# A change to a kernel

A Trainium2 kernel in Tile for eight cores. Each change is traced through the code before it is run; then its result is given, and at the end why.

## The inputs

From the reference program:

~~~python
D_MODEL = 1024
BATCH = 1
SEQ = 2048
DEPTH = 2
GRID_W = 64
CTX_LEN = 256
EPS = 1e-6
GDN_QK_HEADS = 8
GDN_V_HEADS = 16
GDN_HEAD_DIM = 128
GDN_QK_W = GDN_QK_HEADS * GDN_HEAD_DIM
GDN_V_W = GDN_V_HEADS * GDN_HEAD_DIM
GDN_QKV_W = 2 * GDN_QK_W + GDN_V_W
GDN_IN_W = GDN_QKV_W + GDN_V_W + 4 * GDN_V_HEADS
GDN_CHUNK = 64
LRU_W = D_MODEL
LRU_BLOCKS = 4
LRU_BS = LRU_W // LRU_BLOCKS
RG_C = 8.0
CONV_W = 4
CONV_LEFT = 2
N_GDN = (DEPTH + 1) // 2
N_LRU = DEPTH // 2
kernel_name = "hybrid_gdn_rglru_prefix_dit"
~~~

The reference program's inputs, by name, type and shape, before any split over the cores:

~~~text
x: bfloat16 [1, 2048, 1024]
c: bfloat16 [1, 1024]
ctx: bfloat16 [1, 256, 1024]
c_ctx: bfloat16 [1024]
mod_w: bfloat16 [2, 1024, 3072]
mod_b: bfloat16 [2, 3072]
norm_g: bfloat16 [2, 1024]
gdn_w_in: bfloat16 [1, 1024, 6208]
gdn_conv: bfloat16 [1, 4, 4096]
gdn_a_log: bfloat16 [1, 2, 16]
gdn_dt_bias: bfloat16 [1, 2, 16]
gdn_norm_g: bfloat16 [1, 128]
gdn_w_out: bfloat16 [1, 2048, 1024]
lru_w_in: bfloat16 [1, 1024, 2048]
lru_conv_w: bfloat16 [1, 4, 1024]
lru_conv_b: bfloat16 [1, 1024]
lru_w_r: bfloat16 [1, 2, 4, 256, 256]
lru_b_r: bfloat16 [1, 2, 1024]
lru_w_i: bfloat16 [1, 2, 4, 256, 256]
lru_b_i: bfloat16 [1, 2, 1024]
lru_lambda: bfloat16 [1, 2, 1024]
lru_w_out: bfloat16 [1, 1024, 1024]
final_g: bfloat16 [1024]
~~~

## The kernel

This version passes the check below. Parts that the changes do not touch are left out, as marked.

~~~python
import numpy as np
import ml_dtypes
import concourse.bass as bass
from concourse import mybir
BF = mybir.dt.bfloat16
F = mybir.dt.float32
ACT = mybir.ActivationFunctionType
OP = mybir.AluOpType
ALL = ("core_a", "core_b", "hbm")
RG = [list(range(8))]
EPS = 1e-6
NCH = 18
HALO = 259
OWN = 294
def input_shard_spec():
    return {"mod_w": (None, None, ALL), "mod_b": (None, ALL)}
NQB = 2
def _bwd_chunk(n):
    return 1 - n if n < 2 else 19 - n
def _rev(t, a, b):
    return t[:, b : (a - 1 if a else None) : -1]
def kernel(tc, ins, outs):
    nc = tc.nc
    PS = bass.MemoryType.PSUM
    bf = ml_dtypes.bfloat16
    out_dram = outs[0][0]
    pid = nc.sync.partition_id()
    r = np.arange(128)
    eye = np.eye(128)
    mneg = np.zeros((128, 4, 128))
    mneg[:, 0:2] = np.where(r[None, :] >= r[:, None], 0.0, -30000.0)[:, None]
    mneg[:, 2:4] = np.where(r[None, :] <= r[:, None], 0.0, -30000.0)[:, None]
    off = np.where((r[:, None] // 32) != (r[None, :] // 32), 1.0, 0.0)
    ndiag = -(1.0 - eye)
    esel3 = np.zeros((128, 36))
# ... lines 36 to 40 left out
    i16 = np.tile(np.eye(16).reshape(1, 256), (128, 1))
# ... lines 42 to 55 left out
    cp = es.enter_context(tc.tile_pool(name="const", bufs=1))
    psA = es.enter_context(tc.tile_pool(name="psA", bufs=5, space=PS))
    psS = es.enter_context(tc.tile_pool(name="psS", bufs=3, space=PS))
    def PA(dt=F, n=512):
        return psA.tile([128, n], dt, name="pa", tag="pa")
    def PG():
        return psA.tile([128, 4, 128], F, name="pg", tag="pa")
    def PSq():
        return psS.tile([128, 4, 128], F, name="pq", tag="pq")
    cbt = cp.tile([128, cb.shape[1]], BF, name="cbt")
    IDN = cbt[:, 0:128]
    MNEG = cbt[:, 128:640].rearrange("p (a b) -> p a b", a=4)
    OFF = cbt[:, 640:768]
    NDIAG = cbt[:, 768:896]
    E3 = cbt[:, 896:932]
    E2 = cbt[:, 932:968]
    cft = cp.tile([128, 256], F, name="cft")
    TRIF, TRIB = cft[:, 0:128], cft[:, 128:256]
    I16 = cbt[:, 968:1224].rearrange("p (a b) -> p a b", a=16)
    OFF16 = cbt[:, 1224:1352]
    ones_f = cp.tile([128, 128], F, name="ones_f")
    nc.vector.memset(ones_f[:], 1.0)
    ones_b = cp.tile([128, 128], BF, name="ones_b")
    nc.vector.memset(ones_b[:], 1.0)
    epst = cp.tile([128, 1], F, name="epst")
    nc.vector.memset(epst[:], EPS)
    onec = cp.tile([128, 1], F, name="onec")
    nc.vector.memset(onec[:], 1.0)
    eps_on = cp.tile([128, 1], F, name="eps_on")
    nc.vector.memset(eps_on[:], 512.0 * EPS * 4.0 * EPS)
    powc = cp.tile([128, 18], F, name="powc")
    nc.gpsimd.memset(powc[:], -0.5)
    powh = cp.tile([128, 18], F, name="powh")
    nc.gpsimd.memset(powh[:], 0.5)
    P0 = cp.tile([128, 128], BF, name="P0")
    P1 = cp.tile([128, 128], BF, name="P1")
    P2 = cp.tile([128, 128], BF, name="P2")
    nc.vector.memset(P0[:], 0.0)
    nc.gpsimd.memset(P1[0:32, :], 0.0)
    nc.gpsimd.memset(P2[:], 0.0)
    def rows(src):
        return src.rearrange("a (b p) -> (a b) p", p=128)
    nc.scalar.dma_start(out=P0[0:8, :], in_=rows(ins["c"][:]))
# ... lines 99 to 102 left out
    Pm = cp.tile([128, 256], F, name="Pm")
    Pc = cp.tile([128, 128], F, name="Pc")
# ... lines 105 to 107 left out
    kk_p = es.enter_context(tc.tile_pool(name="kk", bufs=1))
    o_acc = kk_p.tile([128, NCH, 2, 128], BF, name="o_acc", tag="kA")
    zs = kk_p.tile([128, 2, NCH * 128], BF, name="zs", tag="kB")
    qT = kk_p.tile([128, NCH, 128], BF, name="qT", tag="kC")
    xT = kk_p.tile([128, 8, OWN], BF, name="xT")
    g4 = kk_p.tile([128, NCH, 4], F, name="g4")
    lw = es.enter_context(tc.tile_pool(name="lw", bufs=1))
    es1 = ExitStack()
    gp = es1.enter_context(tc.tile_pool(name="gdn", bufs=1))
    kvt = gp.tile([128, NCH, 3, 128], BF, name="kvt")
    ktok = kvt[:, :, 0, :]
    vtok = kvt[:, :, 1:3, :]
    kkf = gp.tile([128, NCH, 128], BF, name="kkf")
    kk16 = gp.tile([128, NCH, 128], BF, name="kk16")
    kko = gp.tile([128, NCH, 128], BF, name="kko")
    kqs = gp.tile([128, NCH, 128], BF, name="kqs")
    rk2 = gp.tile([128, NCH], F, name="rk2")
    qbd = []
    for i in range(NQB):
        t = gp.tile([128, 16, 2, 128], BF, name=f"qbd{i}")
        nc.gpsimd.memset(t[:], 0.0)
        qbd.append(t)
    Sst = [gp.tile([128, 4, 128], BF, name=f"S{i}") for i in range(2)]
    nc.vector.memset(Sst[0][:], 0.0)
    gcT3 = gp.tile([128, 2, 128], BF, name="gcT3")
    nsT3 = gp.tile([128, 2, 128], BF, name="nsT3")
    egT = gp.tile([128, 128], BF, name="egT")
    neg_eg = gp.tile([128, NCH, 4], F, name="neg_eg")
    kds = gp.tile([128, NCH, 4], F, name="kds")
    glx = gp.tile([128, NCH, 4], F, name="glx")
    es2 = ExitStack()
    wp = es2.enter_context(tc.tile_pool(name="win", bufs=1, side="right"))
    Wg = lw.tile([128, 8, 768], BF, name="Wg", tag="Wg")
    Wab = wp.tile([128, 8, 64], BF, name="Wab")
    irk = wp.tile([128, NCH], F, name="irk")
    Wsel = wp.tile([128, 8, 4, 2], BF, name="Wsel")
    win = ins["gdn_w_in"][0].rearrange("(k p) c -> p k c", p=128)
    hT = lw.tile([128, 8, NCH * 128], BF, name="hT", tag="big")
    diag0 = wp.tile([128, 4, 4, 128], BF, name="diag0")
    es3 = ExitStack()
    xp = es3.enter_context(tc.tile_pool(name="xp", bufs=3))
    xl = ins["x"][0].rearrange("(n p) d -> p n d", p=128)
    xts = {}
    def load_x(c0, nb):
        xt = xp.tile([128, 4, 1024], BF, name="xt", tag="xt")
        src = ins["ctx"][0].rearrange("(n p) d -> p n d", p=128) if c0 == 0 else xl[:, c0 - 2 : c0 - 2 + nb]
        nc.sync.dma_start(out=xt[:, 0:nb], in_=src)
        xts[c0] = xt
    modws = []
    for l in range(2):
        modw = xp.tile([128, 8, 384], BF, name=f"modw{l}", bufs=1)
# ... lines 159 to 162 left out
    sct = cp.tile([128, 16], F, name="sct")
    nc.scalar.activation(sct[:], Pc[:, 0:16], ACT.Tanh, scale=0.5)
    sc2 = cp.tile([128, 16], F, name="sc2")
    nc.vector.scalar_tensor_tensor(sc2[:], sct[:], 1.0, Pc[:, 0:16], OP.add, OP.mult)
    scb = cp.tile([128, 8, 2], BF, name="scb")
# ... lines 168 to 176 left out
    mymod = cp.tile([128, 3, 2, 2], F, name="mymod")
    mb = Pc[:, 16:22].rearrange("p (l t) -> p t l", l=2).unsqueeze(3).broadcast_to([128, 3, 2, 2])
    mmi = nc.vector.tensor_tensor(mymod[:], pmod[:, 0:12].rearrange("p (t l v) -> p t l v", t=3, l=2), mb, OP.add)
    modall = cp.tile([128, 8, 12], F, name="modall")
    mymod_f = mymod[:].rearrange("p t l v -> p (t l v)")
    with tc.collective(replica_groups=RG, shared_outs=[modall[:]], sems=1) as cc:
        (recv,) = cc.sems
        inc = cc.remote_dma_broadcast_einops(modall[:], mymod_f, remote_sem=recv, repeat="R p f -> S p R f")
        cc.wait_inc(recv, inc, acquire=[modall[:]])
    with tc.issue_after(mmi.ins):
        nc.vector.memset(Wg[:, :, 0:1], 0.0)
# ... lines 188 to 206 left out
    owt = cp.tile([128, 34], F, name="owt")
    nc.sync.dma_start(out=owt[:], in_=own_d[bass.ds(pid, 1), :].broadcast_to([128, 34]))
    dtb = cp.tile([128, 4], BF, name="dtb")
    alg = cp.tile([128, 4], BF, name="alg")
# ... lines 211 to 213 left out
    MOD = modall[:].rearrange("p R (t q) -> p (R t) q", t=3)
    Gm = cp.tile([128, 8, 4], F, name="Gm")
# ... lines 216 to 218 left out
    def SHIFT(l, v, m):
        return MOD[:, m, 2 * l + v : 2 * l + v + 1]
    def SCALE(l, v, m):
        return Gm[:, m, 2 * l + v : 2 * l + v + 1]
    def GATE(l, v, m):
        return MOD[:, 16 + m, 2 * l + v : 2 * l + v + 1]
    def param_T(i, P):
        pt = PA(BF, 1024)
        nc.tensor.transpose(pt[:, 0:128], P[:], IDN)
        nc.vector.tensor_copy(Pm[:, i * 128 : i * 128 + 128], pt[:, 0:128])
    ssq = wp.tile([128, NCH], F, name="ssq")
    rst = wp.tile([128, NCH], F, name="rst")
    jp = es3.enter_context(tc.tile_pool(name="junk", bufs=1))
    rp = es2.enter_context(tc.tile_pool(name="raw", bufs=2, side="right"))
    def hblk(blk):
# ... lines 234 to 238 left out
        for c in blk:
            if c % 2 == 0:
                jk = jp.tile([128, 1024], BF, name="jk")
                nc.scalar.activation(jk[:], xt[:, c - c0], ACT.Square, accum_out=ssq[:, c : c + 1])
            else:
                jk = jp.tile([128, 1024], BF, name="jk2")
# ... lines 245 to 263 left out
    def inproj(chunks, early=False):
        def PI(dt=F, n=512):
            if early:
                return psS.tile([128, n], dt, name="pi", tag="pq")
            return PA(dt, n)
# ... lines 269 to 273 left out
        raw = rp.tile([128, 4, 387], BF, name="raw")
# ... lines 275 to 285 left out
        vT = rp.tile([128, 2, 384], BF, name="vT")
        kT = rp.tile([128, 3, 128], BF, name="kT")
        for m in (1, 2, 3, 0):
# ... lines 289 to 291 left out
            th = rp.tile([128, 384], BF, name="th")
# ... lines 293 to 301 left out
        for i, c in enumerate(chunks):
# ... lines 303 to 306 left out
            jk = rp.tile([128, 128], BF, name="jks")
            sk = rp.tile([128, 1], F, name="sk")
# ... lines 309 to 323 left out
    def zproj(chunks):
        c0, n = chunks[0], len(chunks) * 128
        t0 = c0 * 128
        for m in range(2):
            ps = PA()
            for k in range(8):
                nc.tensor.matmul(ps[:, 0:n], lhsT=Wg[:, k, 512 + m * 128 : 640 + m * 128], rhs=hT[:, k, t0 : t0 + n], start=(k == 0), stop=(k == 7))
            th = rp.tile([128, 384], BF, name="th")
            tanhs.append(nc.scalar.activation(th[:, 0:n], ps[:, 0:n], ACT.Tanh, scale=0.5))
            nc.vector.scalar_tensor_tensor(zs[:, m, t0 : t0 + n], th[:, 0:n], 1.0, ps[:, 0:n], OP.add, OP.mult)
            nc.vector.tensor_scalar(zs[:, m, t0 : t0 + n], zs[:, m, t0 : t0 + n], ngh[:], None, OP.mult)
            yield
    Ds = {}
    GN = ((0, 2), (2, 4), (6, 4), (10, 4), (14, 4))
# ... lines 338 to 342 left out
    def d_free(g):
        return g < 3 or (GN[g - 3][0] + GN[g - 3][1] - 1) in s0_done
    def both(a, b):
        la = lb = True
        while la or lb:
            la = la and next(a, "end") != "end"
            lb = lb and next(b, "end") != "end"
            yield
    def dpart(g):
# ... lines 352 to 354 left out
        D = dp.tile([128, 4, 4, 128], BF, name="D", bufs=3)
# ... lines 356 to 366 left out
    def vpart(g):
        n0, G = GN[g]
        D = Ds[g]
        vdf = dp.tile([128, 4, G, 32], BF, name="vdf", tag="vdf")
        vdb = dp.tile([128, 2, G, 32], BF, name="vdb", tag="vdb")
# ... lines 372 to 379 left out
        A = 4 * G
        scr1 = nc.dram_tensor(f"scr1_{g}", [A, 4, 32, 32], BF)
        scr2 = nc.dram_tensor(f"scr2_{g}", [8, A, 2, 16, 16], BF)
# ... lines 383 to 385 left out
        NB = 8 * A
        xin = dp.tile([128, 16, 16], BF, name="xin")
# ... lines 388 to 392 left out
    def back(g, eng):
        xin, scr2 = xins[g]
        NB = 32 * GN[g][1]
        X = dp.tile([128, 16, 16], F, name="X")
        tmp = dp.tile([128, 16, 16], F, name="tmp")
# ... lines 398 to 404 left out
        xo = dp.tile([128, 2, 16, 16], BF, name="xo")
        hb = NB // 2
        XT = X[:].rearrange("p a b -> p b a")
# ... lines 408 to 414 left out
    def group_a(g, eng):
        yield from dpart(g)
        yield from vpart(g)
        yield from back(g, eng)
    def idle(k):
        for _ in range(k):
            yield
    def until(f):
        while not f():
            yield
    v_done = set()
    def mark(g):
        v_done.add(g)
        yield
    def back2(g):
        yield from back(g, nc.gpsimd)
    def group_b(g):
        A = 4 * GN[g][1]
        qb = qbd[g % NQB]
        for i in range(8):
            q = slice(16 * i, 16 * i + 16)
            nc.sync.dma_start(out=qb[q, 0:A].rearrange("p a m c -> p (a m) c")[:, :, q], in_=scrs[g][i].rearrange("a m r c -> r (a m) c"))
    def pair(t, n):
        a, b = n, _bwd_chunk(n)
        st = b - a
        e = b + (1 if st > 0 else -1)
        return t[:, a : (e if e >= 0 else None) : st]
    def step(g, n):
        n0, G = GN[g]
        i = n - n0
        D = Ds[g]
        cf, cb_ = n, _bwd_chunk(n)
        ch = (cf, cf, cb_, cb_)
        u, jn = n // 9, (n % 9) * 4
        qb = qbd[g % NQB]
        Q16 = qb[:, i : 4 * G : G, 0, :]
        T16 = qb[:, i : 4 * G : G, 1, :]
        def d4(t):
            return t.rearrange("p (d h) c -> p d h c", d=2)
        def b4(t):
            return pair(t, n).unsqueeze(2).broadcast_to([128, 2, 2, 128])
        Ot = sq.tile([128, 4, 128], BF, name="Ot")
        Vo = sq.tile([128, 4, 128], BF, name="Vo")
        Pt = sq.tile([128, 4, 128], BF, name="Pt", bufs=3)
        nc.vector.tensor_tensor(d4(Ot[:]), d4(D[:, i]), b4(kk16), OP.mult)
        nc.vector.tensor_tensor(d4(Vo[:]), d4(D[:, i]), b4(kko), OP.mult)
        (nc.gpsimd if n >= 10 else nc.vector).tensor_tensor(d4(Pt[:]), d4(D[:, i]), b4(kqs), OP.mult)
        yield
# ... lines 463 to 465 left out
        zt = sq.tile([128, 4, 128], BF, name="zt")
        nc.scalar.copy(zt[:], pz[:])
        Ke = sq.tile([128, 4, 128], BF, name="Ke")
        nc.gpsimd.tensor_tensor(d4(Ke[:]), b4(ktok), neg_eg[:, n].rearrange("p (d h) -> p d h", d=2).unsqueeze(3).broadcast_to([128, 2, 2, 128]), OP.mult)
# ... lines 470 to 473 left out
        for s in range(4):
            nc.tensor.matmul(pz2[:, s, :], lhsT=Q16[:, s, :], rhs=zt[:, s], start=(s == 0 and n < 6), stop=True, skip_group_check=True)
        QT = sq.tile([128, 4, 128], BF, name="QT")
        if n >= 6:
            nc.scalar.copy(QT[:], pz2[:])
        else:
            nc.vector.tensor_tensor(QT[:], pz2[:], T16, OP.add)
        pz3 = PG()
        for s in range(4):
            nc.tensor.matmul(pz3[:, s, :], lhsT=zt[:, s], rhs=Q16[:, s, :], start=(s == 0), stop=True, skip_group_check=True)
        Qd = sq.tile([128, 4, 128], BF, name="Qd")
        nc.vector.tensor_tensor(Qd[:], pz3[:], Q16, OP.add)
        kds2 = sq.tile([128, 4], F, name="kds2")
        nc.vector.tensor_tensor(kds2[:].rearrange("p (d h) -> p d h", d=2), kds[:, n].rearrange("p (d h) -> p d h", d=2), pair(rk2, n).unsqueeze(2).broadcast_to([128, 2, 2]), OP.mult)
        Kd = sq.tile([128, 4, 128], BF, name="Kd", bufs=3)
        nc.gpsimd.tensor_tensor(d4(Kd[:]), b4(ktok), kds2[:].rearrange("p (d h) -> p d h", d=2).unsqueeze(3).broadcast_to([128, 2, 2, 128]), OP.mult)
        yield
        ebc = sq.tile([128, 4, 128], BF, name="ebc")
        nc.sync.dma_start(out=ebc[:].rearrange("p s t -> p (s t)"), in_=eg_d[n : n + 1].rearrange("n s t -> n (s t)").broadcast_to([128, 512]))
        py = PG()
        for s in range(4):
            nc.tensor.matmul(py[:, s, :], lhsT=Vo[:, s], rhs=QT[:, s, :], start=(s == 0), stop=True, skip_group_check=True)
        yt = sq.tile([128, 4, 128], BF, name="yt")
        nc.scalar.copy(yt[:], py[:])
        yield
        cur = [Qd[:, s, :] for s in range(4)]
        for it in range(3):
            pq = PG()
            Qn = sq.tile([128, 4, 128], BF, name="Qn", tag="Qn", bufs=4)
            pe_add = it < (0 if n < 6 else 1 if n < 10 else 2)
            if pe_add:
                nc.tensor.matmul(pq[:], lhsT=IDN, rhs=Qd[:], start=True, stop=False, skip_group_check=True)
            for s in range(4):
                nc.tensor.matmul(pq[:, s, :], lhsT=yt[:, s], rhs=cur[s], start=(s == 0 and not pe_add), stop=True, skip_group_check=True)
            if pe_add:
                nc.scalar.copy(Qn[:], pq[:])
            else:
                nc.vector.tensor_tensor(Qn[:], pq[:], Qd[:], OP.add)
            cur = [Qn[:, s] for s in range(4)]
            yield
        pw = PG()
        for s in range(4):
            nc.tensor.matmul(pw[:, s, :], lhsT=Ke[:, s], rhs=cur[s], start=(s == 0), stop=True, skip_group_check=True)
        wT = sq.tile([128, 4, 128], BF, name="wT")
        nc.scalar.copy(wT[:], pw[:])
        qd = sq.tile([128, 4, 128], BF, name="qd")
        nc.vector.tensor_tensor(d4(qd[:]), d4(ebc[:]), b4(qT), OP.mult)
        yield
        S0, S1 = Sst[n % 2], Sst[(n + 1) % 2]
# ... lines 523 to 527 left out
        ysb = sq.tile([128, 4, 128], BF, name="ysb")
# ... lines 529 to 548 left out
    def onorm(ca, cb2):
        sel = slice(ca, cb2 + 1, cb2 - ca)
        oq = fp.tile([128, 2, 2, 128], BF, name="oq")
        nc.vector.tensor_tensor(oq[:], o_acc[:, sel], o_acc[:, sel], OP.mult)
        q2 = fp.tile([128, 2, 128], BF, name="q2")
        nc.scalar.activation(q2[:], qT[:, sel, :], ACT.Square, scale=0.256)
        yield
        pn = PG()
        nc.tensor.matmul(pn[:], lhsT=ones_b[:], rhs=oq[:].rearrange("p a h t -> p (a h) t"), start=True, stop=False, skip_group_check=True)
        for c in range(2):
            nc.tensor.matmul(pn[:, 2 * c : 2 * c + 2], lhsT=ones_b[:], rhs=q2[:, c : c + 1, :].broadcast_to([128, 2, 128]), start=False, stop=True, skip_group_check=True)
        rs = fp.tile([128, 2, 2, 128], F, name="rs")
        rsf = rs[:].rearrange("p a h t -> p (a h) t")
        with tc.issue_after(pre6.ins):
            nc.scalar.activation(rsf, pn[:], ACT.Ln, bias=eps_on[:], scale=1.0 / 128)
        rsb = fp.tile([128, 2, 2, 128], BF, name="rsb")
        nc.scalar.activation(rsb[:], rs[:], ACT.Exp, scale=-0.5)
        yield
        fo = rsb
        nc.vector.tensor_tensor(fo[:], o_acc[:, sel], rsb[:], OP.mult)
        yield
        for a, c in enumerate((ca, cb2)):
            for h in range(2):
                zc = zs[:, h, c * 128 : c * 128 + 128]
                if c < 2:
                    dst = sendb[:, 4 * c : 4 * c + 4, h, HALO + 2 : HALO + 34]
                    nc.gpsimd.tensor_tensor(dst, fo[:, a, h].rearrange("p (S t) -> p S t", S=4), zc.rearrange("p (S t) -> p S t", S=4), OP.mult)
                else:
                    r0 = 2 * (c - 2)
                    dst = sendb[:, :, h, 2:258].rearrange("p S (c r) -> p S c r", r=32)[:, :, :, r0 : r0 + 2]
                    eng = nc.gpsimd if (h == 0 and a == 0) else nc.vector
                    eng.tensor_tensor(dst, fo[:, a, h].rearrange("p (r S c) -> p S c r", r=2, S=8), zc.rearrange("p (r S c) -> p S c r", r=2, S=8), OP.mult)
    def run(g):
        for _ in g:
            pass
    def mix(a, b, ra=1, rb=1):
        live = [True, True]
        while any(live):
            for q, (g, r_) in enumerate(((a, ra), (b, rb))):
                for _ in range(r_):
                    if live[q] and next(g, "end") == "end":
                        live[q] = False
    def chain(*gs):
        for g in gs:
            yield from g
    pab = PA()
    pab_first = [True]
    def gate_mm(blk):
        for c in blk:
            for k in range(8):
                nc.tensor.matmul(pab[:, c * 8 : c * 8 + 8], lhsT=hT[:, k, c * 128 : c * 128 + 128], rhs=Wsel[:, k].rearrange("p g c -> p (g c)"), start=pab_first[0], stop=(k == 7), skip_group_check=True)
                pab_first[0] = False
    run(hblk([0, 1]))
    run(hblk([2, 3, 4, 5]))
    param_T(1, P2)
    ngh = cp.tile([128, 1], F, name="ngh")
# ... lines 605 to 620 left out
    gt = es3.enter_context(tc.tile_pool(name="gates", bufs=1))
    bias8 = gt.tile([128, 2, 2, 2], F, name="bias8")
    nc.vector.memset(bias8[:], 0.0)
    nc.vector.tensor_copy(bias8[:, :, 0, :], dtb[:].rearrange("p (d h) -> p d h", d=2))
    coef8 = gt.tile([128, 2, 2, 2], F, name="coef8")
# ... lines 626 to 629 left out
    sgn8 = gt.tile([128, 2, 2, 2], F, name="sgn8")
    nc.vector.memset(sgn8[:], 1.0)
    nc.vector.memset(sgn8[:, :, 1, :], -1.0)
    def f8(t):
        return t[:].rearrange("p a b c -> p (a b c)").unsqueeze(1).broadcast_to([128, NCH, 8])
    zz = gt.tile([128, NCH, 8], F, name="zz")
    nc.vector.tensor_tensor(zz[:], pab[:, 0 : NCH * 8].rearrange("p (c e) -> p c e", e=8), f8(sgn8), OP.mult)
    nc.vector.tensor_tensor(zz[:], zz[:], f8(bias8), OP.add)
    az = gt.tile([128, NCH, 8], F, name="az")
    nc.vector.scalar_tensor_tensor(az[:], zz[:], -1.0, zz[:], OP.mult, OP.min)
    ez = gt.tile([128, NCH, 8], F, name="ez")
    with tc.issue_after(preg.ins):
        nc.scalar.activation(ez[:], az[:], ACT.Exp)
    lamn = gt.tile([128, 16], F, name="lamn")
    LAM = Pm[:, 104:120]
# ... lines 645 to 647 left out
    lz = gt.tile([128, NCH, 8], F, name="lz")
    nc.scalar.activation(lz[:], ez[:], ACT.Ln, bias=onec[:])
    sp4 = cp.tile([128, 16], F, name="sp4")
    nc.scalar.activation(sp4[:], lamn[:], ACT.Ln, bias=onec[:])
    lmx = gt.tile([128, 16], F, name="lmx")
    nc.vector.tensor_scalar(lmx[:], LAM, -1.0, 0.0, OP.mult, OP.max)
    nc.vector.tensor_tensor(sp4[:], sp4[:], lmx[:], OP.add)
    nsp4 = cp.tile([128, 16], F, name="nsp4")
# ... lines 656 to 659 left out
    lbs = gt.tile([128, NCH, 4], F, name="lbs")
    for kd, dst in ((0, g4), (1, lbs)):
        src = lz[:].rearrange("p c (d k h) -> p c d k h", d=2, k=2)
# ... lines 663 to 669 left out
    gcs = gt.tile([128, NCH * 4], F, name="gcs")
    nc.vector.tensor_copy(gcs[:], pcs[:, 0:72])
    gtot = gt.tile([128, NCH * 4], F, name="gtot")
    nc.vector.tensor_copy(gtot[:], pcs[:, 72:144])
    lbf = lbs[:].rearrange("p n s -> p (n s)")
    nsv = gt.tile([128, NCH * 4], F, name="nsv")
    nc.vector.tensor_tensor(nsv[:], lbf, gcs[:], OP.subtract)
    kdt = gt.tile([128, NCH * 4], F, name="kdt")
    nc.vector.tensor_tensor(kdt[:], nsv[:], gtot[:], OP.add)
    egt = gt.tile([128, NCH * 4], F, name="egt")
# ... lines 680 to 683 left out
    def split_T(srcf, parts, dstT):
        st = gt.tile([128, 2, parts, 36], BF, name="spl", tag="spl", bufs=2)
        cur = srcf
        for i in range(parts):
            s3 = cur.rearrange("p (u c) -> p u c", u=2)
            nc.vector.tensor_copy(st[:, :, i, :], s3)
            if i + 1 < parts:
                nx = gt.tile([128, NCH * 4], F, name="nx", tag="nx", bufs=2)
                nc.vector.tensor_tensor(nx[:].rearrange("p (u c) -> p u c", u=2), s3, st[:, :, i, :], OP.subtract)
                cur = nx[:]
        K = parts * 36
# ... lines 695 to 700 left out
    egb = gt.tile([128, NCH * 4], BF, name="egb")
# ... lines 702 to 705 left out
    eg_d = nc.dram_tensor("eg_d", [NCH, 4, 128], BF)
    nc.sync.dma_start(out=eg_d[:].rearrange("n s t -> (n s) t"), in_=egT[0:72, :])
    es3.close()
    dp = es1.enter_context(tc.tile_pool(name="dp", bufs=2, reuse_waits="tile"))
    sq = es1.enter_context(tc.tile_pool(name="seq", bufs=2, reuse_waits="tile"))
    mix(group_a(0, nc.gpsimd), inproj([16, 17], True), 1, 2)
    run(inproj([4, 5], True))
    run(inproj([14, 15], True))
    run(dpart(1))
    run(vpart(1))
    with tc.issue_after(xin_dma[1].ins):
        group_b(0)
    mix(inproj([6, 7], True), chain(idle(4), back(1, nc.gpsimd)))
    group_b(1)
    mix(inproj([12, 13], True), dpart(2), 2, 1)
    ip_done = []
    def tail():
        yield from inproj([8, 9])
        yield from inproj([10, 11])
        ip_done.append(1)
        fillers.append(chain(vpart(2), dpart(3), vpart(3), idle(2), back2(2), back2(3), until(lambda: 4 in v_done), back2(4)))
        fillers.append(chain(idle(8), dpart(4), vpart(4), idle(6), mark(4)))
        for blk in zall:
            yield from zproj(blk)
    def ctx_halo():
        for h in range(2):
            nc.vector.tensor_copy(sendb[:, 1:8, h, HALO : HALO + 2], sendb[:, 0:7, h, HALO + 32 : HALO + 34])
            nc.gpsimd.tensor_copy(sendb[:, 0:7, h, HALO + 34 : HALO + 35], sendb[:, 1:8, h, HALO + 2 : HALO + 3])
        yield
    def xtrans():
        for m in range(8):
            pt = PA(BF, 1024)
            sl = slice(m * 128, m * 128 + 128)
            nc.tensor.transpose(pt[:, 0:128], xo_t[:, 0, sl], IDN)
            nc.tensor.transpose(pt[:, 128:256], xo_t[:, 1, sl], IDN)
            nc.tensor.transpose(pt[:, 256:294], xo_t[0:38, 2, sl], IDN[0:38, 0:38])
            nc.any.tensor_copy(xT[:, m, 2:258], pt[:, 0:256])
            nc.any.tensor_copy(xT[:, m, 0:2], pt[:, 256:258])
            nc.any.tensor_copy(xT[:, m, 258:294], pt[:, 258:294])
            yield
    def wload():
# ... lines 747 to 749 left out
        for k in range(4):
            nc.gpsimd.dma_start(out=Wo0[:, 4 * k : 4 * k + 4], in_=wo0_d[:, 4 * k : 4 * k + 4])
            yield
        xcr = ins["x"][0].rearrange("(r c) d -> c r d", c=64)
        for c in range(8):
            nc.sync.dma_start(out=xo_t[32 * (c % 4) : 32 * (c % 4) + 32, c // 4, :], in_=xcr[bass.ds(pid * 8 + c, 1), :, :].rearrange("a r d -> (a r) d"))
            if c % 2 == 1:
                yield
        nc.sync.dma_start(out=xo_t[0:2, 2, :], in_=xcr[bass.ds((pid * 8 + 63) % 64, 1), 30:32, :].rearrange("a r d -> (a r) d"))
        nc.sync.dma_start(out=xo_t[2:3, 2, :], in_=xcr[bass.ds((pid * 8 + 8) % 64, 1), 0:1, :].rearrange("a r d -> (a r) d"))
        cx = ins["ctx"][0]
        nc.sync.dma_start(out=xo_t[3:5, 2, :], in_=cx[bass.ds((pid * 32 + 254) % 256, 2), :])
        nc.sync.dma_start(out=xo_t[5:37, 2, :], in_=cx[bass.ds(pid * 32, 32), :])
        nc.sync.dma_start(out=xo_t[37:38, 2, :], in_=cx[bass.ds((pid * 32 + 32) % 256, 1), :])
        for _ in range(6):
            yield
        yield from xtrans()
    grp = {n: g for g, (n0, G) in enumerate(GN) for n in range(n0, n0 + G)}
    live = []
    tick = 0
    nstep = 0
    z = tail()
    zdone = False
    norms = []
    b_want = []
    b_done = {0, 1}
    fillers = []
    while nstep < 18 or live or norms or fillers:
        if nstep < 18 and tick % 4 == 0 and grp[nstep] in b_done:
            live.append([nstep, step(grp[nstep], nstep), 0])
            nstep += 1
        for L in list(live):
            n = L[0]
            if next(L[1], "end") == "end":
                live.remove(L)
                if n >= 10:
                    norms.append(onorm(_bwd_chunk(n), n))
                continue
            L[2] += 1
            if L[2] == 1:
                s0_done.add(n)
            if L[2] == 3 and n == 1:
                b_want.append(2)
            if L[2] == 3 and n in (5, 9):
                b_want.append(grp[n] + 2)
        while b_want and b_want[0] in a_fin:
            b_done.add(b_want[0])
            group_b(b_want.pop(0))
        for _ in range(0 if zdone else (4 if not ip_done else tick % 2)):
            if next(z, "end") == "end":
                zdone = True
                es2.close()
                Wo0 = lw.tile([128, 16, 1024], BF, name="Wo0", tag="big")
                es4 = ExitStack()
                op = es4.enter_context(tc.tile_pool(name="own", bufs=1, reuse_waits="tile"))
                xo_t = lw.tile([128, 3, 1024], BF, name="xo_t", tag="Wg")
                sendb = op.tile([128, 8, 2, OWN], BF, name="sendb")
                for h in range(2):
                    nc.gpsimd.memset(sendb[:, 0:1, h, 0:2], 0.0)
                    nc.gpsimd.memset(sendb[:, 7:8, h, 258:259], 0.0)
                    nc.gpsimd.memset(sendb[:, 0:1, h, HALO : HALO + 2], 0.0)
                    nc.gpsimd.memset(sendb[:, 7:8, h, HALO + 34 : HALO + 35], 0.0)
                fp = es4.enter_context(tc.tile_pool(name="fin", bufs=2, reuse_waits="tile"))
                with tc.issue_after(tanhs[-1].ins):
                    pre6 = nc.scalar.preload_act_table_set("natural_log_exp_and_others")
                fillers.append(chain(onorm(0, 1), ctx_halo()))
                fillers.append(wload())
                break
        for q in (fillers, norms):
            for g in list(q[:3]):
                if next(g, "end") == "end":
                    q.remove(g)
        tick += 1
    for h in range(2):
        lasth = nc.vector.tensor_copy(sendb[:, 1:8, h, 0:2], sendb[:, 0:7, h, 256:258])
        nc.scalar.copy(sendb[:, 0:7, h, 258:259], sendb[:, 1:8, h, 2:3])
    rcv = lw.tile([128, 8, 2 * OWN], BF, name="rcv", tag="Wg")
    sb3 = sendb[:].rearrange("p S h t -> p S (h t)")
    with tc.collective(replica_groups=RG, shared_outs=[rcv[:]], sems=1) as cc:
        (recv,) = cc.sems
        inc = cc.remote_dma_broadcast_einops(rcv[:], sb3, remote_sem=recv, rearrange="R p S f -> S p R f")
        trig = [q for q in nc.cur_bb.bb.instructions if "Remote" in type(q).__name__ or "Remote" in str(getattr(q, "opcode", ""))][-1]
        cc.wait_inc(recv, inc, acquire=[rcv[:]])
    es4.close()
    es1.close()
    lw2 = es.enter_context(tc.tile_pool(name="lw2", bufs=1, reuse_waits="tile"))
    Wi1 = lw2.tile([128, 8, 2048], BF, name="Wi1", tag="Wi1")
    wi1_d = ins["lru_w_in"][0].rearrange("(k p) c -> p k c", p=128)
    Wri = lw2.tile([128, 2, 2, 4, 2, 256], BF, name="Wri")
    Wo1 = lw2.tile([128, 8, 1024], BF, name="Wo1")
    gbc = lw2.tile([128, 1024], BF, name="gbc")
    with tc.issue_after(trig):
        for h in range(2):
            nc.gpsimd.dma_start(out=Wi1[:, :, 1024 * h : 1024 * h + 1024], in_=wi1_d[:, :, 1024 * h : 1024 * h + 1024])
# ... lines 844 to 847 left out
        nc.gpsimd.dma_start(out=Wo1[:], in_=ins["lru_w_out"][0].rearrange("(k p) c -> p k c", p=128))
        nc.gpsimd.dma_start(out=gbc[:], in_=ins["final_g"][:].unsqueeze(0).broadcast_to([128, 1024]))
    diag1 = lw2.tile([128, 8, 4, 128], BF, name="diag1")
    for m in range(8):
        for j in range(4):
            nc.vector.tensor_scalar(diag1[:, m, j, :], IDN, Pm[:, 32 + j * 8 + m : 33 + j * 8 + m], None, OP.mult)
    hp = es.enter_context(tc.tile_pool(name="hp", bufs=1, reuse_waits="tile"))
    f1 = es.enter_context(tc.tile_pool(name="f1", bufs=2, reuse_waits="tile"))
    x1T = kk_p.tile([128, 8, OWN], F, name="x1T", tag="kA")
    x1q = hp.tile([128, 8, OWN], BF, name="x1q", tag="u4")
    for m in range(8):
        ps = PA()
        for k in range(16):
            nc.tensor.matmul(ps[:, 0:OWN], lhsT=Wo0[:, k, m * 128 : m * 128 + 128], rhs=rcv[:, k // 2, (k % 2) * OWN : (k % 2) * OWN + OWN], start=(k == 0), stop=(k == 15))
        nc.vector.scalar_tensor_tensor(x1T[:, m, 0:HALO], ps[:, 0:HALO], GATE(0, 0, m), xT[:, m, 0:HALO], OP.mult, OP.add)
        nc.vector.scalar_tensor_tensor(x1T[:, m, HALO:OWN], ps[:, HALO:OWN], GATE(0, 1, m), xT[:, m, HALO:OWN], OP.mult, OP.add)
        nc.scalar.activation(x1q[:, m], x1T[:, m], ACT.Square)
    pn = PG()
    pnf = pn[:].rearrange("p a b -> p (a b)")
    for m in range(8):
        nc.tensor.matmul(pnf[:, 0:OWN], lhsT=ones_b[:], rhs=x1q[:, m], start=(m == 0), stop=(m == 7))
    rs1 = hp.tile([128, OWN], F, name="rs1")
    nc.scalar.activation(rs1[:], pnf[:, 0:OWN], ACT.Ln, bias=epst[:], scale=1.0 / 1024)
    nc.scalar.activation(rs1[:], rs1[:], ACT.Exp, scale=-0.5)
    h1 = hp.tile([128, 8, OWN], BF, name="h1")
    for m in range(8):
        nc.vector.tensor_tensor(h1[:, m], x1T[:, m], rs1[:], OP.mult)
        nc.scalar.activation(h1[:, m, 0:HALO], h1[:, m, 0:HALO], ACT.Identity, bias=SHIFT(1, 0, m), scale=SCALE(1, 0, m))
        nc.vector.tensor_scalar(h1[:, m, HALO:OWN], h1[:, m, HALO:OWN], SCALE(1, 1, m), SHIFT(1, 1, m), OP.mult, OP.add)
    xb = hp.tile([128, 8, OWN], BF, name="xb")
    xc = kk_p.tile([128, 8, 288], BF, name="xc", tag="kC")
    hbr = cp.tile([128, 32], F, name="hbr")
    nc.vector.tensor_scalar(hbr[:], Pm[:, 72:104], 0.5, None, OP.mult)
    gp2 = es.enter_context(tc.tile_pool(name="gp2", bufs=2, reuse_waits="tile"))
    avbv = lw.tile([128, 2, 2, 8, 288], F, name="avbv", tag="big")
# ... lines 883 to 885 left out
    thi = kk_p.tile([128, 2, 8, 288], BF, name="thi", tag="kB")
    rsum = cp.tile([128, 2, 2, 8], F, name="rsum")
# ... lines 888 to 905 left out
    def gpart(nblk):
        for m in (2 * nblk, 2 * nblk + 1):
            mo = m % 2
            for d in range(2):
                e = d * 8 + m
                for gate in range(2):
# ... lines 912 to 915 left out
                    if gate == 0:
                        thr = gp2.tile([128, 288], F, name="thr", bufs=3)
# ... lines 918 to 923 left out
                a2 = gp2.tile([128, 288], F, name="a2")
# ... lines 925 to 927 left out
    gz = hp.tile([128, 8, 256], BF, name="gz", tag="u3")
    def zpart(m):
        ps = PSq().rearrange("p a b -> p (a b)")
        for k in range(8):
            nc.tensor.matmul(ps[:, 0:256], lhsT=Wi1[:, k, 1024 + m * 128 : 1152 + m * 128], rhs=h1[:, k, 2:258], start=(k == 0), stop=(k == 7))
        th = f1.tile([128, 256], F, name="th1")
        lasts.append(nc.scalar.activation(th[:], ps[:, 0:256], ACT.Tanh, scale=0.5))
        nc.vector.tensor_scalar(th[:], th[:], 0.25, 0.25, OP.mult, OP.add)
        nc.vector.tensor_tensor(gz[:, m], th[:], ps[:, 0:256], OP.mult)
# ... lines 937 to 947 left out
    summ = hp.tile([128, 2, 2, 8, 2], F, name="summ")
# ... lines 949 to 952 left out
    hv = lw2.tile([128, 2, 8, 288], F, name="hv", tag="Wi1")
# ... lines 954 to 967 left out
    sall = hp.tile([128, 8, 64], F, name="sall")
    sf = summ[:].rearrange("p d s m a -> p (d s m a)")
    with tc.collective(replica_groups=RG, shared_outs=[sall[:]], sems=1) as cc:
        (recv,) = cc.sems
        inc = cc.remote_dma_broadcast_einops(sall[:], sf, remote_sem=recv, repeat="R p f -> S p R f")
        cc.wait_inc(recv, inc, acquire=[sall[:]])
    sv = sall[:].rearrange("p R (d s m a) -> p d a m s R", d=2, s=2, m=8)
    hin = hp.tile([128, 2, 8], F, name="hin")
    for d in range(2):
        Aq = gp2.tile([128, 8, 2, 8], F, name="Aq")
        Hq = gp2.tile([128, 8, 2, 8], F, name="Hq")
# ... lines 979 to 983 left out
        st = gp2.tile([128, 8, 16], F, name="st")
        nc.vector.tensor_tensor_scan(st[:].rearrange("p m s -> p (m s)"), Aq[:].rearrange("p m s R -> p (m s R)"), Hq[:].rearrange("p m s R -> p (m s R)"), 0.0, OP.mult, OP.add)
        oh = owt[:, 2 + 16 * d : 18 + 16 * d].unsqueeze(1).broadcast_to([128, 8, 16])
        nc.vector.tensor_tensor(st[:], st[:], oh, OP.mult)
        nc.vector.tensor_reduce(hin[:, d, :], st[:], mybir.AxisListType.X, OP.add)
    for d in range(2):
        e = 0 if d == 0 else 255
        t1 = gp2.tile([128, 8], F, name="t1")
        nc.vector.tensor_tensor(t1[:], av[:, d, :, e], hin[:, d, :], OP.mult)
        nc.vector.tensor_tensor(bv[:, d, :, e], bv[:, d, :, e], t1[:], OP.add)
    yv = hp.tile([128, 8, 256], BF, name="yv")
    for m in range(8):
# ... lines 996 to 998 left out
        nc.gpsimd.tensor_tensor(yv[:, m], hv[:, 0, m, 0:256], gz[:, m], OP.mult)
    ov = out_dram.rearrange("(r R t c) d -> t c r R d", R=8, t=2, c=4)
    fallb = lw.tile([128, 2, 8, 1024], BF, name="fallb", tag="big")
    pos = [PA() for _ in range(4)]
    for k in range(8):
        for m in range(8):
            nc.tensor.matmul(pos[m // 2][:, (m % 2) * 256 : (m % 2) * 256 + 256], lhsT=Wo1[:, k, m * 128 : m * 128 + 128], rhs=yv[:, k], start=(k == 0 and m % 2 == 0), stop=(k == 7), skip_group_check=True)
    for t in range(2):
        x2b = hp.tile([128, 8, 128], BF, name=f"x2b{t}")
        x2q = hp.tile([128, 8, 128], BF, name=f"x2q{t}")
        for m in range(8):
            o0 = (m % 2) * 256 + t * 128
            nc.vector.scalar_tensor_tensor(x2b[:, m], pos[m // 2][:, o0 : o0 + 128], GATE(1, 0, m), x1T[:, m, 2 + t * 128 : 130 + t * 128], OP.mult, OP.add)
            if m % 4 == 3:
                nc.scalar.activation(x2q[:, m - 3 : m + 1], x2b[:, m - 3 : m + 1], ACT.Square)
# ... lines 1014 to 1016 left out
        rs2 = hp.tile([128, 1], F, name=f"rs2{t}")
        nc.vector.tensor_scalar(rs2[:], pn[:, 0, 0:1], 1.0 / 1024, EPS, OP.mult, OP.add)
        nc.gpsimd.tensor_tensor(rs2[:], rs2[:], powc[:, 0:1], OP.pow)
        pt = psS.tile([128, 1024], BF, name="ptf", tag="pq")
        for m in range(8):
            nc.tensor.transpose(pt[:, m * 128 : m * 128 + 128], x2b[:, m], IDN)
        fin = hp.tile([128, 1024], BF, name=f"fin{t}")
        nc.vector.scalar_tensor_tensor(fin[:], pt[:], rs2[:], gbc[:], OP.mult, OP.mult)
        fall = fallb[:, t]
        with tc.collective(replica_groups=RG, shared_outs=[fall], sems=1) as cc:
            (recv,) = cc.sems
            inc = cc.remote_dma_broadcast_einops(fall, fin[:], remote_sem=recv, repeat="R p f -> S p R f")
            cc.wait_inc(recv, inc, acquire=[fall])
        for c in range(4):
            (nc.sync if c % 2 == 0 else nc.scalar).dma_start(out=ov[t, c], in_=fall[32 * c : 32 * c + 32])
    es.close()
~~~

## The check

Each version is built for the chip and then run in the instruction-level simulator with its race detector on. The run must end, and the outputs must be finite and agree with the reference within bounds. A version can fail by a data race, a semaphore race, a deadlock, NaN or inf, wrong values, a read of memory that it has not written, or a refusal by the build. The simulator fills memory that was never written with NaN and refuses most reads of bytes that still belong to an earlier tile. Tile gives a tile its slot at its first write; tiles of one tag take their slots in the order in which the code first writes them, while other ready work may be reordered; a deadlock over slots is found when the kernel is built.

## Change 1, to the kernel above

~~~diff
--- before.py
+++ after.py
@@ -1,6 +1,7 @@
 import numpy as np
 import ml_dtypes
 import concourse.bass as bass
+from concourse.replica_groups import get_cc_xor_peer_info
 from concourse import mybir
 BF = mybir.dt.bfloat16
 F = mybir.dt.float32
@@ -12,6 +13,9 @@
 NCH = 18
 HALO = 259
 OWN = 294
+N1 = 192
+N2 = OWN - N1
+H2 = 67
 def input_shard_spec():
     return {"mod_w": (None, None, ALL), "mod_b": (None, ALL)}
 NQB = 2
@@ -455,18 +459,14 @@
             return pair(t, n).unsqueeze(2).broadcast_to([128, 2, 2, 128])
         Ot = sq.tile([128, 4, 128], BF, name="Ot")
         Vo = sq.tile([128, 4, 128], BF, name="Vo")
-        Pt = sq.tile([128, 4, 128], BF, name="Pt", bufs=3)
         nc.vector.tensor_tensor(d4(Ot[:]), d4(D[:, i]), b4(kk16), OP.mult)
         nc.vector.tensor_tensor(d4(Vo[:]), d4(D[:, i]), b4(kko), OP.mult)
-        (nc.gpsimd if n >= 10 else nc.vector).tensor_tensor(d4(Pt[:]), d4(D[:, i]), b4(kqs), OP.mult)
         yield
         pz = PG()
         for s in range(4):
             nc.tensor.matmul(pz[:, s, :], lhsT=Ot[:, s], rhs=T16[:, s, :], start=(s == 0), stop=True, skip_group_check=True)
         zt = sq.tile([128, 4, 128], BF, name="zt")
         nc.scalar.copy(zt[:], pz[:])
-        Ke = sq.tile([128, 4, 128], BF, name="Ke")
-        nc.gpsimd.tensor_tensor(d4(Ke[:]), b4(ktok), neg_eg[:, n].rearrange("p (d h) -> p d h", d=2).unsqueeze(3).broadcast_to([128, 2, 2, 128]), OP.mult)
         yield
         pz2 = PG()
         if n >= 6:
@@ -483,10 +483,6 @@
             nc.tensor.matmul(pz3[:, s, :], lhsT=zt[:, s], rhs=Q16[:, s, :], start=(s == 0), stop=True, skip_group_check=True)
         Qd = sq.tile([128, 4, 128], BF, name="Qd")
         nc.vector.tensor_tensor(Qd[:], pz3[:], Q16, OP.add)
-        kds2 = sq.tile([128, 4], F, name="kds2")
-        nc.vector.tensor_tensor(kds2[:].rearrange("p (d h) -> p d h", d=2), kds[:, n].rearrange("p (d h) -> p d h", d=2), pair(rk2, n).unsqueeze(2).broadcast_to([128, 2, 2]), OP.mult)
-        Kd = sq.tile([128, 4, 128], BF, name="Kd", bufs=3)
-        nc.gpsimd.tensor_tensor(d4(Kd[:]), b4(ktok), kds2[:].rearrange("p (d h) -> p d h", d=2).unsqueeze(3).broadcast_to([128, 2, 2, 128]), OP.mult)
         yield
         ebc = sq.tile([128, 4, 128], BF, name="ebc")
         nc.sync.dma_start(out=ebc[:].rearrange("p s t -> p (s t)"), in_=eg_d[n : n + 1].rearrange("n s t -> n (s t)").broadcast_to([128, 512]))
@@ -498,6 +494,17 @@
         yield
         cur = [Qd[:, s, :] for s in range(4)]
         for it in range(3):
+            if it == 0:
+                Ke = sq.tile([128, 4, 128], BF, name="Ke")
+                nc.gpsimd.tensor_tensor(d4(Ke[:]), b4(ktok), neg_eg[:, n].rearrange("p (d h) -> p d h", d=2).unsqueeze(3).broadcast_to([128, 2, 2, 128]), OP.mult)
+            elif it == 1:
+                kds2 = sq.tile([128, 4], F, name="kds2")
+                nc.vector.tensor_tensor(kds2[:].rearrange("p (d h) -> p d h", d=2), kds[:, n].rearrange("p (d h) -> p d h", d=2), pair(rk2, n).unsqueeze(2).broadcast_to([128, 2, 2]), OP.mult)
+                Kd = sq.tile([128, 4, 128], BF, name="Kd")
+                nc.gpsimd.tensor_tensor(d4(Kd[:]), b4(ktok), kds2[:].rearrange("p (d h) -> p d h", d=2).unsqueeze(3).broadcast_to([128, 2, 2, 128]), OP.mult)
+            else:
+                Pt = sq.tile([128, 4, 128], BF, name="Pt")
+                (nc.gpsimd if n >= 10 else nc.vector).tensor_tensor(d4(Pt[:]), d4(D[:, i]), b4(kqs), OP.mult)
             pq = PG()
             Qn = sq.tile([128, 4, 128], BF, name="Qn", tag="Qn", bufs=4)
             pe_add = it < (0 if n < 6 else 1 if n < 10 else 2)
@@ -571,11 +578,15 @@
             for h in range(2):
                 zc = zs[:, h, c * 128 : c * 128 + 128]
                 if c < 2:
-                    dst = sendb[:, 4 * c : 4 * c + 4, h, HALO + 2 : HALO + 34]
+                    dst = sendb2[:, 4 * c : 4 * c + 4, h, H2 + 2 : H2 + 34]
                     nc.gpsimd.tensor_tensor(dst, fo[:, a, h].rearrange("p (S t) -> p S t", S=4), zc.rearrange("p (S t) -> p S t", S=4), OP.mult)
                 else:
                     r0 = 2 * (c - 2)
-                    dst = sendb[:, :, h, 2:258].rearrange("p S (c r) -> p S c r", r=32)[:, :, :, r0 : r0 + 2]
+                    if 4 <= r0 < 28:
+                        dst = sendb1[:, :, h].rearrange("p S (c r) -> p S c r", r=24)[:, :, :, r0 - 4 : r0 - 2]
+                    else:
+                        r8 = r0 if r0 < 4 else r0 - 24
+                        dst = sendb2[:, :, h, 2:66].rearrange("p S (c r) -> p S c r", r=8)[:, :, :, r8 : r8 + 2]
                     eng = nc.gpsimd if (h == 0 and a == 0) else nc.vector
                     eng.tensor_tensor(dst, fo[:, a, h].rearrange("p (r S c) -> p S c r", r=2, S=8), zc.rearrange("p (r S c) -> p S c r", r=2, S=8), OP.mult)
     def run(g):
@@ -729,8 +740,8 @@
             yield from zproj(blk)
     def ctx_halo():
         for h in range(2):
-            nc.vector.tensor_copy(sendb[:, 1:8, h, HALO : HALO + 2], sendb[:, 0:7, h, HALO + 32 : HALO + 34])
-            nc.gpsimd.tensor_copy(sendb[:, 0:7, h, HALO + 34 : HALO + 35], sendb[:, 1:8, h, HALO + 2 : HALO + 3])
+            nc.vector.tensor_copy(sendb2[:, 1:8, h, H2 : H2 + 2], sendb2[:, 0:7, h, H2 + 32 : H2 + 34])
+            nc.gpsimd.tensor_copy(sendb2[:, 0:7, h, H2 + 34 : H2 + 35], sendb2[:, 1:8, h, H2 + 2 : H2 + 3])
         yield
     def xtrans():
         for m in range(8):
@@ -764,6 +775,23 @@
         for _ in range(6):
             yield
         yield from xtrans()
+    def exchange(src, n, o0):
+        dst = rcv[:, o0 : o0 + 16 * n].rearrange("p (S f) -> p S f", S=8)
+        with tc.collective(replica_groups=RG, shared_outs=[dst], sems=1) as cc:
+            (recv,) = cc.sems
+            inc = cc.remote_dma_broadcast_einops(dst, src[:].rearrange("p S h t -> p S (h t)"), remote_sem=recv, rearrange="R p S f -> S p R f")
+            cc.wait_inc(recv, inc, acquire=[dst])
+    def oproj(m, n, o0):
+        ps = PA()
+        for k in range(16):
+            nc.tensor.matmul(ps[:, 0:n], lhsT=Wo0[:, k, m * 128 : m * 128 + 128], rhs=rcv[:, o0 + k * n : o0 + k * n + n], start=(k == 0), stop=(k == 15))
+        return ps
+    def oproj1():
+        for m in range(8):
+            ps = oproj(m, N1, 0)
+            xv = xT[:, m, 2:258].rearrange("p (c r) -> p c r", r=32)[:, :, 4:28]
+            nc.vector.scalar_tensor_tensor(xv, ps[:, 0:N1].rearrange("p (c r) -> p c r", r=24), GATE(0, 0, m), xv, OP.mult, OP.add)
+            yield
     grp = {n: g for g, (n0, G) in enumerate(GN) for n in range(n0, n0 + G)}
     live = []
     tick = 0
@@ -774,8 +802,9 @@
     b_want = []
     b_done = {0, 1}
     fillers = []
-    while nstep < 18 or live or norms or fillers:
-        if nstep < 18 and tick % 4 == 0 and grp[nstep] in b_done:
+    rcv = None
+    while nstep < 18 or live or norms or len(fillers) > 1:
+        if nstep < 18 and tick % 3 == 0 and grp[nstep] in b_done:
             live.append([nstep, step(grp[nstep], nstep), 0])
             nstep += 1
         for L in list(live):
@@ -783,10 +812,10 @@
             if next(L[1], "end") == "end":
                 live.remove(L)
                 if n >= 10:
-                    norms.append(onorm(_bwd_chunk(n), n))
+                    norms.append(chain(onorm(_bwd_chunk(n), n), mark(100 + n)))
                 continue
             L[2] += 1
-            if L[2] == 1:
+            if L[2] == 7:
                 s0_done.add(n)
             if L[2] == 3 and n == 1:
                 b_want.append(2)
@@ -803,12 +832,13 @@
                 es4 = ExitStack()
                 op = es4.enter_context(tc.tile_pool(name="own", bufs=1, reuse_waits="tile"))
                 xo_t = lw.tile([128, 3, 1024], BF, name="xo_t", tag="Wg")
-                sendb = op.tile([128, 8, 2, OWN], BF, name="sendb")
+                sendb1 = op.tile([128, 8, 2, N1], BF, name="sendb1")
+                sendb2 = op.tile([128, 8, 2, N2], BF, name="sendb2")
                 for h in range(2):
-                    nc.gpsimd.memset(sendb[:, 0:1, h, 0:2], 0.0)
-                    nc.gpsimd.memset(sendb[:, 7:8, h, 258:259], 0.0)
-                    nc.gpsimd.memset(sendb[:, 0:1, h, HALO : HALO + 2], 0.0)
-                    nc.gpsimd.memset(sendb[:, 7:8, h, HALO + 34 : HALO + 35], 0.0)
+                    nc.gpsimd.memset(sendb2[:, 0:1, h, 0:2], 0.0)
+                    nc.gpsimd.memset(sendb2[:, 7:8, h, 66:67], 0.0)
+                    nc.gpsimd.memset(sendb2[:, 0:1, h, H2 : H2 + 2], 0.0)
+                    nc.gpsimd.memset(sendb2[:, 7:8, h, H2 + 34 : H2 + 35], 0.0)
                 fp = es4.enter_context(tc.tile_pool(name="fin", bufs=2, reuse_waits="tile"))
                 with tc.issue_after(tanhs[-1].ins):
                     pre6 = nc.scalar.preload_act_table_set("natural_log_exp_and_others")
@@ -819,17 +849,19 @@
             for g in list(q[:3]):
                 if next(g, "end") == "end":
                     q.remove(g)
+        if 115 in v_done:
+            v_done.remove(115)
+            rcv = lw.tile([128, 16 * OWN], BF, name="rcv", tag="Wg")
+            exchange(sendb1, N1, 0)
+            fillers.append(chain(idle(5), oproj1()))
         tick += 1
     for h in range(2):
-        lasth = nc.vector.tensor_copy(sendb[:, 1:8, h, 0:2], sendb[:, 0:7, h, 256:258])
-        nc.scalar.copy(sendb[:, 0:7, h, 258:259], sendb[:, 1:8, h, 2:3])
-    rcv = lw.tile([128, 8, 2 * OWN], BF, name="rcv", tag="Wg")
-    sb3 = sendb[:].rearrange("p S h t -> p S (h t)")
-    with tc.collective(replica_groups=RG, shared_outs=[rcv[:]], sems=1) as cc:
-        (recv,) = cc.sems
-        inc = cc.remote_dma_broadcast_einops(rcv[:], sb3, remote_sem=recv, rearrange="R p S f -> S p R f")
-        trig = [q for q in nc.cur_bb.bb.instructions if "Remote" in type(q).__name__ or "Remote" in str(getattr(q, "opcode", ""))][-1]
-        cc.wait_inc(recv, inc, acquire=[rcv[:]])
+        nc.vector.tensor_copy(sendb2[:, 1:8, h, 0:2], sendb2[:, 0:7, h, 64:66])
+        nc.scalar.copy(sendb2[:, 0:7, h, 66:67], sendb2[:, 1:8, h, 2:3])
+    exchange(sendb2, N2, 16 * N1)
+    trig = [q for q in nc.cur_bb.bb.instructions if "Remote" in type(q).__name__ or "Remote" in str(getattr(q, "opcode", ""))][-1]
+    while fillers:
+        run(fillers.pop(0))
     es4.close()
     es1.close()
     lw2 = es.enter_context(tc.tile_pool(name="lw2", bufs=1, reuse_waits="tile"))
@@ -853,14 +885,15 @@
             nc.vector.tensor_scalar(diag1[:, m, j, :], IDN, Pm[:, 32 + j * 8 + m : 33 + j * 8 + m], None, OP.mult)
     hp = es.enter_context(tc.tile_pool(name="hp", bufs=1, reuse_waits="tile"))
     f1 = es.enter_context(tc.tile_pool(name="f1", bufs=2, reuse_waits="tile"))
-    x1T = kk_p.tile([128, 8, OWN], F, name="x1T", tag="kA")
+    x1T = xT
     x1q = hp.tile([128, 8, OWN], BF, name="x1q", tag="u4")
     for m in range(8):
-        ps = PA()
-        for k in range(16):
-            nc.tensor.matmul(ps[:, 0:OWN], lhsT=Wo0[:, k, m * 128 : m * 128 + 128], rhs=rcv[:, k // 2, (k % 2) * OWN : (k % 2) * OWN + OWN], start=(k == 0), stop=(k == 15))
-        nc.vector.scalar_tensor_tensor(x1T[:, m, 0:HALO], ps[:, 0:HALO], GATE(0, 0, m), xT[:, m, 0:HALO], OP.mult, OP.add)
-        nc.vector.scalar_tensor_tensor(x1T[:, m, HALO:OWN], ps[:, HALO:OWN], GATE(0, 1, m), xT[:, m, HALO:OWN], OP.mult, OP.add)
+        ps = oproj(m, N2, 16 * N1)
+        for dst, a, b, w in ((xT[:, m, 0:6], 0, 6, 0), (xT[:, m, 30:254].rearrange("p (c r) -> p c r", r=32)[:, :, 0:8], 6, 62, 0), (xT[:, m, 254:259], 62, 67, 0), (xT[:, m, HALO:OWN], 67, 102, 1)):
+            src = ps[:, a:b]
+            if b - a == 56:
+                src = src.rearrange("p (c r) -> p c r", r=8)
+            nc.vector.scalar_tensor_tensor(dst, src, GATE(0, w, m), dst, OP.mult, OP.add)
         nc.scalar.activation(x1q[:, m], x1T[:, m], ACT.Square)
     pn = PG()
     pnf = pn[:].rearrange("p a b -> p (a b)")
@@ -1003,6 +1036,7 @@
     for k in range(8):
         for m in range(8):
             nc.tensor.matmul(pos[m // 2][:, (m % 2) * 256 : (m % 2) * 256 + 256], lhsT=Wo1[:, k, m * 128 : m * 128 + 128], rhs=yv[:, k], start=(k == 0 and m % 2 == 0), stop=(k == 7), skip_group_check=True)
+    fins = []
     for t in range(2):
         x2b = hp.tile([128, 8, 128], BF, name=f"x2b{t}")
         x2q = hp.tile([128, 8, 128], BF, name=f"x2q{t}")
@@ -1022,11 +1056,20 @@
             nc.tensor.transpose(pt[:, m * 128 : m * 128 + 128], x2b[:, m], IDN)
         fin = hp.tile([128, 1024], BF, name=f"fin{t}")
         nc.vector.scalar_tensor_tensor(fin[:], pt[:], rs2[:], gbc[:], OP.mult, OP.mult)
-        fall = fallb[:, t]
-        with tc.collective(replica_groups=RG, shared_outs=[fall], sems=1) as cc:
-            (recv,) = cc.sems
-            inc = cc.remote_dma_broadcast_einops(fall, fin[:], remote_sem=recv, repeat="R p f -> S p R f")
-            cc.wait_inc(recv, inc, acquire=[fall])
+        fins.append(fin)
+    with tc.collective(replica_groups=RG, shared_outs=[fallb[:]], sems=2) as cc:
+        for arm in tc.SwitchCoreId([mybir.EngineType.Pool]):
+            rank = arm.logical % 8
+            peer = [get_cc_xor_peer_info(arm.logical - rank + r_, r_, node_id_4=arm.node_id_4) for r_ in range(8)]
+            if not rank:
+                cc.wait_entry_barrier(synchronizes=[fallb[:, :, 1:8]])
+            for t in range(2):
+                if rank:
+                    cc.remote_dma(fallb[:, t, rank, :], fins[t][:], remote_sem=cc.sems[t], pid=peer[rank].peer_pid, routing_id=peer[rank].peer_routing_id, dma_engine_mask=peer[rank].peer_dma_mask)
+                else:
+                    cc.wait_inc(cc.sems[t], sum(bin(p.peer_dma_mask).count("1") for p in peer[1:]), acquire=[fallb[:, t, 1:8]])
+    for t in range(2):
+        nc.vector.tensor_copy(fallb[:, t, 0, :], fins[t][:])
         for c in range(4):
-            (nc.sync if c % 2 == 0 else nc.scalar).dma_start(out=ov[t, c], in_=fall[32 * c : 32 * c + 32])
+            (nc.sync if c % 2 == 0 else nc.scalar).dma_start(out=ov[t, c], in_=fallb[32 * c : 32 * c + 32, t])
     es.close()
~~~

### Trace

1. Hunks in diff order.
 - Import of `get_cc_xor_peer_info`; constants `N1 = 192`, `N2 = 102`, `H2 = 67`.
 - `step`: `Ke`, `kds2`/`Kd` and `Pt` move into the `it` loop; `Pt` and `Kd` drop from 3 slots to 2.
 - `onorm`, `ctx_halo`: `sendb` becomes `sendb1` (tokens of rows 4 to 27) and `sendb2` (the rest, halos, context).
 - New `exchange`, `oproj`, `oproj1`: `rcv` is flat, tag "Wg", and `xT` is updated in place.
 - Driver: a step every 3 ticks, `s0_done` at the 7th segment, `mark(100 + n)`, a first exchange at 115, leftover fillers run after the second exchange.
 - `x1T = xT` (bf16, tag "kA" unused now); the second projection has four destination pieces.
 - Output: two broadcasts become one collective with `sems=2`, in which ranks 1 to 7 send to rank 0; the output DMAs follow on every core.

2. Does D get freed too early? The printed yields of `step` are: 1 after `Vo`, 2 after `zt`, 3 after `Qd`, 4 after `yt`, 5 to 7 in the `it` loop, 8 after `qd`. `Pt`, now D's last printed reader, is emitted with `it == 2`, inside segment 7. `if L[2] == 7: s0_done.add(n)` fires just after that segment, so `d_free(3)` becomes true after step 1's `Pt`, and `d_free(4)` after step 3's. Steps 0 to 5 need only groups 0 and 1, already in `b_done`, so no loop forms between `d_free` and stepping.

3. Do the two-slot tags hold at the 3-tick pace? Step n+2 begins 6 ticks after step n, and older steps run first in a tick, so a tile written in segment w may be read up to segment w+6. `Ke`: written 5, read 8, bound 11. `Vo`: 1, 4, bound 7. `Qd`: 3, 7, bound 9. `ebc`: 4, 8, bound 10. `Kd` has bound 12 and `Pt` 13; their readers are in lines left out of `step`, past segment 8. `Qn` has four slots and three tiles a step: step n's third is reused by step n+2's first, at segment 11 of step n, while its printed read is segment 8. Nothing printed exceeds a bound.

4. Is `sendb1` complete when 115 is marked? `r0 = 2 * (c - 2)` with `4 <= r0 < 28` gives c = 4 to 15. Step 10 covers chunks 9 and 10, step 12 covers 7 and 12, step 15 covers 4 and 15. Norms are queued in order, have equal length, and the oldest three advance together, so norms 10 to 14 are emitted before 15's mark. Twelve chunks times 2 rows fill all 24 columns of each `r=24` run.

5. Are the token maps right? First column: `sendb1` c=0, r=4 lands in `xv` column 4, `xT` column 6. Middle: c=3, r=10 is source 3*24+6 = 78, and `xv` places it at 2+96+10 = 108. Last: c=7, r=27 is source 191, `xT` 253. For `sendb2`, `ps[0:6]` is two halo columns plus c=0 r 0..3, written to `xT[0:6]`. `ps[6:62]` is seven runs of 8 beginning at 30 with stride 32; the last is 222..229, c=6 r 28..31 and c=7 r 0..3. `ps[62:67]` goes to 254..258. Context 67..101 goes to 259..293, gate 1. The halo sources 64:66 and 2:3 match the old 256:258 and 2:3. The maps agree.

6. Does the receive layout match? `dst` is [128, 8, 2n], so element (R, h, t) sits at `o0 + (2R+h)*n + t`; `oproj` reads `o0 + k*n`. The second region begins at 16*192 = 3072 and ends at 4704 = 16*294, inside `rcv`. The remote write of the second half therefore touches none of the bytes that `oproj1` may still be reading.

7. Can `rcv` or `oproj1` overtake `xo_t` and `xT`? Both use tag "Wg" with one slot. `wload` is queued when `z` ends and has about 22 printed yields before `xtrans` is complete. Step 15 starts at tick 45 at the earliest, needs group 4, and then runs over 8 segments plus the norm's. `idle(5)` follows. The order is by tick count rather than by a guard, and parts of the generators are left out; the available counts place `xtrans` first. The residual in bf16 loses rounding only, as `x2b` already does.

8. Space: `sendb1` + `sendb2` is 6144 + 3264 = 9408 bytes, the old `sendb` size; `rcv` is also 9408, below `Wg`'s 12288. `Pt` and `Kd` shrink. No growth worth a sum.

9. The output collective, rank by rank. Is readiness covered? Only rank 0 writes `cc.wait_entry_barrier(...)`. Ranks 1 to 7 call `cc.remote_dma`; the earlier collectives show a send with no explicit barrier, so a send may carry its own wait, but no printed line proves it. The Trainium skill does not say. This remains a possible race against `avbv`, which held tag "big" on rank 0.

10. Are the waits matched? Each t has its own semaphore `cc.sems[t]`, and rank 0's target sums the peers' engine masks. Seven senders each increment the one for its t. No increment of t=1 can fill t=0's count.

11. Who writes `fallb[:, t, 1:8]` on ranks 1 to 7? In the old code `repeat="R p f -> S p R f"` delivered all eight slices to every core. Now, for rank 3, the arm sends `fins[t]` into peer 0's slice 3, and no core addresses rank 3's `fallb`. The only local write is `nc.vector.tensor_copy(fallb[:, t, 0, :], fins[t][:])`, slice 0. Then, outside the switch, `dma_start(out=ov[t, c], in_=fallb[32 * c : 32 * c + 32, t])` reads all eight slices on every core.

12. Is that read harmless? For t=0 on rank 3, 7*1024 bf16 values per partition are read without a writer under the name `fallb`. The slot is tag "big", where `avbv` (2*2*8*288*4 = 36864 bytes) covered the 32768 bytes of `fallb`. So the bytes are an earlier tile's or poisoned, and a refusal or NaN in that core's output follows. `shared_outs=[fallb[:]]` may make the builder regard the tile as written, but delivers no data there. No line limits the DMAs to rank 0. The case closes only if solely rank 0's result and reads count, which no printed line states.

13. Weighing: the step reordering, split layout and exchange hold on the printed counts. The entry barrier of step 9 is only possible. The unguarded reads of step 12 occur on seven cores on every schedule. The forecast is a failure by reading unwritten or stale bytes, with a substantial chance of passing if only rank 0 is judged.

Verdict before the run: it reads memory that it has not written, or goes out of bounds (chance of passing: 45 in 100).

### Result

The version read memory that it had not written, or went out of bounds.

~~~text
concourse.bass_interp.WorkerFailure: Worker process crashed during simulation: 3 (exit code 1), 5 (exit code 1), 6 (exit code 1), 8 (exit code 1)
Worker 3 raised RuntimeError: Attempt to read data for sbuf tensor fallb_5751 (id: 671) accessed memory that's potentially conflicting with
- avbv_5080 (line 915, id: 614)
(The other workers' errors are in this exception's `raised`, and on stderr.)
~~~

## Trying a fix

Steps 11 and 12 found this fault: worker 3's refused read of `fallb_5751` (id 671), over bytes of `avbv_5080` (id 614), is the unguarded output DMA where only rank 0 received slices 1:8. Every core needs all slices; broadcasting inside the merged collective supplies them without assuming only rank 0 counts.

~~~diff
--- before.py
+++ after.py
@@ -1059,16 +1059,8 @@
         fins.append(fin)
     with tc.collective(replica_groups=RG, shared_outs=[fallb[:]], sems=2) as cc:
-        for arm in tc.SwitchCoreId([mybir.EngineType.Pool]):
-            rank = arm.logical % 8
-            peer = [get_cc_xor_peer_info(arm.logical - rank + r_, r_, node_id_4=arm.node_id_4) for r_ in range(8)]
-            if not rank:
-                cc.wait_entry_barrier(synchronizes=[fallb[:, :, 1:8]])
-            for t in range(2):
-                if rank:
-                    cc.remote_dma(fallb[:, t, rank, :], fins[t][:], remote_sem=cc.sems[t], pid=peer[rank].peer_pid, routing_id=peer[rank].peer_routing_id, dma_engine_mask=peer[rank].peer_dma_mask)
-                else:
-                    cc.wait_inc(cc.sems[t], sum(bin(p.peer_dma_mask).count("1") for p in peer[1:]), acquire=[fallb[:, t, 1:8]])
+        for t in range(2):
+            inc = cc.remote_dma_broadcast_einops(fallb[:, t], fins[t][:], remote_sem=cc.sems[t], repeat="R p f -> S p R f")
+            cc.wait_inc(cc.sems[t], inc, acquire=[fallb[:, t]])
     for t in range(2):
-        nc.vector.tensor_copy(fallb[:, t, 0, :], fins[t][:])
         for c in range(4):
             (nc.sync if c % 2 == 0 else nc.scalar).dma_start(out=ov[t, c], in_=fallb[32 * c : 32 * c + 32, t])
~~~

Each of eight senders adds 2 to the receiver's own semaphore for each t, so 16 means all eight slices of that half are present, and `acquire` holds the output DMAs for them. The merged collective, its two semaphores and `fins` stay. New risk: two broadcasts in one collective is not printed elsewhere. The order of the new step loop and the split exchange may still hide a race or a value error. That leaves a moderately high chance. Chance of passing: 80 in 100.

The patched version passed the check.

The run confirms the cause: with all eight slices delivered to every core, the refusal is gone and no second fault shows; the patched version was not run on a chip. The patch cures the read but gives up the gather to rank 0 with its per-rank switch. "Every core needs all slices" holds only while every core runs the output DMAs. The import of `get_cc_xor_peer_info` is now unused and could go.

## Why change 1 failed

The deciding rule is the check's own statement: most reads of bytes that still belong to an earlier tile are refused, on whichever core they happen. Before the change, `repeat="R p f -> S p R f"` pushed a slice from each sender to every core, and `acquire=[fall]` made the output DMAs wait for them. On a chip, the code shows, seven cores would store leftover bytes into their outputs (not run).

The trace in hindsight. Steps 11 and 12 decided it, and both hold.

Step 2 is false in one number: "`d_free(4)` after step 3's". `d_free` tests `GN[g - 3][0] + GN[g - 3][1] - 1`, and `GN[1]` is (2, 4), so `d_free(4)` waits for step 5. The step's conclusion stands, since steps 0 to 5 need only groups 0 and 1. Step 1's remark that tag "kA" is unused now is false as well: `o_acc` still has that tag, and only `x1T` left it.

Step 12's doubt, whether the reads of the cores other than rank 0 count, is settled: they do. Whether their output values are compared is not settled, because the patched version gives every core the full result. Step 9's doubt about the senders' readiness is not settled either: the message does not concern it, and the patched version replaces those sends by broadcasts. Steps 3 and 7 leaned on left-out lines.

To carry over. When a broadcast to all cores becomes a gather to one, check that every later read of the slices that only that core receives is confined to it, or that the other cores write those bytes themselves first, since otherwise the bytes there are unwritten or an earlier tile's.
